# A modulated gMLP layer and SwiGLU feed-forward block with residual norms

A Trainium2 kernel in Tile, and a series of changes to it. Each change is traced through the code, then its result is given.

The kernel handles 2048 tokens in four blocks of 512: `v_part`, `us_part` and `y_part` form the gated spatial unit, and the `norm` of `y_part` adds `x`, normalises and stores the rows to `x1d`. Most matmul operands are split by `parts` into an F32R high part and a remainder, and three partial products are summed in PSUM. `ffn_in` and `ffn_out` form the feed-forward products from seven Winograd operands (A11, A12, A22, S1 to S4) kept in the DRAM tiles `hop` and `aop`. Apart from `const` and `small`, SBUF tiles come from pools that `phase` opens, each tag with a fixed number of slots, and PSUM has eight banks under the tag `ps`. Tile derives the waits that the data needs between engines and DMAs from the reads and writes in code order.

## The inputs

The reference program's inputs, by name, type and shape:

~~~text
x: float32 [1, 2048, 1024]
c: float32 [1, 1024]
mod_w: float32 [1, 1024, 6144]
mod_b: float32 [1, 6144]
ln1_g: float32 [1, 1024]
ln1_b: float32 [1, 1024]
ln2_g: float32 [1, 1024]
ln2_b: float32 [1, 1024]
ffn_w_in: float32 [1, 1024, 5632]
ffn_w_out: float32 [1, 2816, 1024]
gm_w_in: float32 [1, 1024, 2048]
gm_b_in: float32 [1, 2048]
gm_ln_g: float32 [1, 1024]
gm_ln_b: float32 [1, 1024]
gm_w_s: float32 [1, 8, 128, 128]
gm_b_s: float32 [1, 8, 128]
gm_w_out: float32 [1, 1024, 1024]
fox_w_in: float32 [0, 1024, 3088]
fox_b_f: float32 [0, 16]
fox_w_out: float32 [0, 1024, 1024]
sb_w_in: float32 [0, 1024, 3072]
sb_w_out: float32 [0, 1024, 1024]
cv_w_in: float32 [0, 1024, 2048]
cv_b_in: float32 [0, 2048]
cv_dw: float32 [0, 31, 1024]
cv_dw_b: float32 [0, 1024]
cv_ln_g: float32 [0, 1024]
cv_ln_b: float32 [0, 1024]
cv_w_out: float32 [0, 1024, 1024]
cv_b_out: float32 [0, 1024]
~~~

## The kernel

This version passes the check below.

~~~python
from contextlib import ExitStack
import concourse.bass as bass
import concourse.tile as tile
from concourse import mybir
from concourse.masks import make_identity
from concourse._compat import with_exitstack
F32 = mybir.dt.float32
F32R = mybir.dt.float32r
AF = mybir.ActivationFunctionType
ALU = mybir.AluOpType
P = 128
D = 1024
S = 2048
TB = 512
NB = S // TB
NT = TB // P
ND = D // P
NK = ND // 2
NP = 11
ALPHA = 2.0 ** 0.25
EPS = 1e-5
A_OF = {1: "A11", 2: "A12", 3: "S4", 4: "A22", 5: "S1", 6: "S2", 7: "S3"}
A_AT = {n: i for i, n in enumerate(("A11", "A12", "A22", "S1", "S2", "S3", "S4"))}
@with_exitstack
def gmlp_swiglu_layer(
    ctx: ExitStack,
    tc: tile.TileContext,
    x, xT, c, modwT, modb,
    wv, wu, wo, wf, wd,
    ws, bs, cols, bv, lnb, ln1g, ln1b, ln2g, ln2b,
    out,
):
    nc = tc.nc
    const = ctx.enter_context(tc.tile_pool(name="const", bufs=1))
    small = ctx.enter_context(tc.tile_pool(name="small", bufs=4))
    psum = ctx.enter_context(tc.tile_pool(name="psum", bufs=8, space=bass.MemoryType.PSUM))
    dram = ctx.enter_context(tc.tile_pool(name="dram", bufs=1, space=bass.MemoryType.DRAM))
    ROW, HALF, UNIT = ([P, D], F32), ([P, 512], F32), ([P, 2, 512], F32R)
    cur, n = {}, [0]
    def phase(side, **tags):
        st = ExitStack()
        for tag, (bufs, kind) in tags.items():
            n[0] += 1
            p = st.enter_context(tc.tile_pool(name=f"{tag}{n[0]}", bufs=bufs, side=side, reuse_waits="tile"))
            cur[tag] = (p, kind)
        return st
    def new(tag, name, kind=None):
        p, (shape, dt) = cur[tag][0], kind or cur[tag][1]
        return p.tile(shape, dt, tag=tag, name=name)
    lo, hi = slice(0, 512), slice(512, 1024)
    def add(o, a, b):
        nc.vector.tensor_tensor(out=o, in0=a, in1=b, op=ALU.add)
    def sub(o, a, b):
        nc.gpsimd.tensor_tensor(out=o, in0=a, in1=b, op=ALU.subtract)
    def bank(name):
        return psum.tile([P, 512], F32, tag="ps", name=name)
    def parts(src, name, tag):
        o = new(tag, name, UNIT)
        nc.scalar.copy(out=o[:, 0, :], in_=src)
        nc.vector.tensor_tensor(out=o[:, 1, :], in0=src, in1=o[:, 0, :].bitcast(F32), op=ALU.subtract)
        return o
    def load_w(src, name, tag="raw"):
        r = new(tag, f"{name}_raw")
        nc.sync.dma_start(out=r, in_=src)
        return [parts(r[:, h * 512 : (h + 1) * 512], f"{name}_{h}", "w") for h in range(2)]
    HL = ((0, 0), (0, 1), (1, 0))
    ident = const.tile([P, P], F32, name="ident")
    make_identity(nc, ident)
    ones = const.tile([P, P], F32, name="ones")
    nc.vector.memset(ones, 1.0)
    mhalf = const.tile([P, 1], F32, name="mhalf")
    nc.gpsimd.memset(mhalf, -0.5)
    modc = const.tile([P, 48], F32, name="modc")
    modbc = const.tile([P, 48], F32, name="modbc")
    nc.gpsimd.dma_start(out=modbc, in_=modb)
    colc = const.tile([P, 2 * ND], F32, name="colc")
    nc.gpsimd.dma_start(out=colc, in_=cols)
    def mod_col(k, d, plus, tag="late"):
        j = k * ND + d
        w = new(tag, f"modw{j}")
        nc.sync.dma_start(out=w, in_=modwT[j])
        nc.vector.scalar_tensor_tensor(
            out=w, in0=w, scalar=1.0, in1=env["cact"], op0=ALU.mult, op1=ALU.mult,
            accum_out=modc[:, j : j + 1],
        )
        nc.vector.tensor_scalar(
            modc[:, j : j + 1], modc[:, j : j + 1], modbc[:, j : j + 1], plus, ALU.add, ALU.add
        )
        return modc[:, j : j + 1]
    def mod_of(to, k, d, plus, tag="late"):
        def make():
            to[d] = mod_col(k, d, plus, tag)
        return make
    def bcast(vec, name, tag="late"):
        t = new(tag, name)
        nc.sync.dma_start(out=t, in_=vec.partition_broadcast(P))
        return t
    def spread(k, name):
        line = dram.tile([ND, P], F32, name=f"{name}_line")
        nc.sync.dma_start(out=line.rearrange("d p -> p d"), in_=modc[:, k * ND : (k + 1) * ND])
        t = new("late", name)
        nc.sync.dma_start(out=t, in_=line.rearrange("d p -> (d p)").partition_broadcast(P))
        return t
    def bn(r, st, q):
        nc.vector.bn_stats(out=st[:, q, :], in_=r[:, q * 512 : (q + 1) * 512])
    def norm_of(st, name):
        mv = small.tile([P, 2], F32, tag="mv", name=f"{name}_mv")
        nc.vector.bn_aggr(out=mv, in_=st)
        ve = small.tile([P, 1], F32, tag="ve", name=f"{name}_ve")
        nc.vector.tensor_scalar(ve, mv[:, 1:2], EPS, None, ALU.add)
        rs = small.tile([P, 1], F32, tag="rs", name=f"{name}_rs")
        nc.gpsimd.tensor_tensor(out=rs, in0=ve, in1=mhalf, op=ALU.pow)
        nw = small.tile([P, 1], F32, tag="nw", name=f"{name}_nw")
        nc.vector.scalar_tensor_tensor(out=nw, in0=rs, scalar=ve, in1=rs, op0=ALU.mult, op1=ALU.mult)
        nc.vector.tensor_scalar(nw, nw, -0.5, 1.5, ALU.mult, ALU.add)
        nc.vector.tensor_tensor(out=rs, in0=rs, in1=nw, op=ALU.mult)
        return mv[:, 0:1], rs
    def normalise(r, st, name):
        mu, rs = norm_of(st, name)
        nm = small.tile([P, 1], F32, tag="nm", name=f"{name}_nm")
        nc.vector.scalar_tensor_tensor(out=nm, in0=mu, scalar=-1.0, in1=rs, op0=ALU.mult, op1=ALU.mult)
        nc.scalar.activation(r, r, AF.Identity, bias=nm, scale=rs)
    def stats_tile(name, groups=2):
        return small.tile([P, groups, 6], F32, tag=f"st{groups}", name=f"{name}_st", bufs=20 if groups == 2 else 1)
    def ahead(makers, depth=2):
        made = [m() for m in makers[:depth]]
        def results():
            for i in range(len(makers)):
                if i + depth < len(makers):
                    made.append(makers[i + depth]())
                yield made[i]
        return results()
    def token_major(operands, nk, name, between=()):
        ps = [[bank(f"{name}_ps{t}{h}") for h in range(2)] for t in range(NT)]
        for k, (a, w) in enumerate(operands):
            for t in range(NT):
                for part, wpart in HL:
                    for h in range(2):
                        nc.tensor.matmul(
                            ps[t][h],
                            lhsT=a[:, part, t * P : (t + 1) * P],
                            rhs=w[h][:, wpart, :],
                            start=(k == 0 and part == 0 and wpart == 0),
                            stop=(k == nk - 1 and part == 1),
                        )
            for f in between[k :: nk]:
                f()
        return ps
    def feature_major(w, rhs, name):
        ps = bank(name)
        n = 0
        for d in range(ND):
            for wpart, part in HL:
                nc.tensor.matmul(
                    ps,
                    lhsT=w[d // 4][:, wpart, (d % 4) * P : (d % 4 + 1) * P],
                    rhs=rhs[d][:, part, :],
                    start=(n == 0),
                    stop=(n == 3 * ND - 1),
                )
                n += 1
        return ps
    x1d = [dram.tile([TB, D], F32, name=f"x1d{b}") for b in range(NB)]
    hop = [[[dram.tile([P, TB], F32, name=f"hop{o}_{k}_{sb}") for sb in range(2)] for k in range(NK)] for o in range(7)]
    aop = [[[dram.tile([P, TB], F32, name=f"aop{o}_{k}_{sb}") for sb in range(2)] for k in range(NP)] for o in range(7)]
    def start():
        cact = new("cact", "cact")
        nc.sync.dma_start(out=cact, in_=c.partition_broadcast(P))
        nc.scalar.activation(cact, cact, AF.Silu)
        env["cact"] = cact
    sh1, sc1, g1, sh2, sc2, g2 = ([None] * ND for _ in range(6))
    env = {}
    def setup_spatial():
        wm = new("bcv", "wm")
        nc.sync.dma_start(out=wm, in_=ws)
        wm3 = wm.rearrange("s (g t) -> s g t", t=P)
        nc.gpsimd.affine_select(
            out=wm3, in_=wm3,
            pattern=[[0, 8], [1, P]], compare_op=ALU.is_ge, fill=0.0, base=0, channel_multiplier=-1,
        )
        lb = new("raw", "lnb_bc")
        nc.sync.dma_start(out=lb, in_=lnb.partition_broadcast(P))
        bsr = new("raw", "bs_row")
        nc.sync.dma_start(out=bsr[0:1, :], in_=bs)
        tb = new("bcv", "tb")
        for q in range(2):
            ps = bank(f"tb_ps{q}")
            for i in range(4):
                g = 4 * q + i
                sl = slice(g * P, (g + 1) * P)
                nc.tensor.matmul(ps[:, i * P : (i + 1) * P], lhsT=lb[:, sl], rhs=wm[:, sl], start=True, stop=False)
                nc.tensor.matmul(ps[:, i * P : (i + 1) * P], lhsT=ones[0:1, :], rhs=bsr[0:1, sl], start=False, stop=True)
            nc.scalar.copy(out=tb[:, q * 512 : (q + 1) * 512], in_=ps)
        env["wm"], env["tb"] = wm, tb
    def v_operands(b, hT):
        def operands(d):
            if b == 0:
                sh1[d] = mod_col(0, d, 0.0, "first")
                sc1[d] = mod_col(1, d, 1.0, "first")
            r = new("xh" if b else "first", f"xT{b}_{d}", HALF)
            nc.sync.dma_start(out=r, in_=xT[d, :, b * TB : (b + 1) * TB])
            nc.vector.tensor_scalar(r, r, sc1[d], sh1[d], ALU.mult, ALU.add)
            hT.append(parts(r, f"hT{b}_{d}", "hT"))
            return hT[d], load_w(wv[d * P : (d + 1) * P, :], f"wv{b}_{d}", "raw" if b else "first")
        return ahead([lambda d=d: operands(d) for d in range(ND)])
    def v_part(b, operands, between):
        ps = token_major(operands, ND, f"v{b}", between)
        if b == 0:
            env["first"].close()
            env["mix"] = phase("left", yT=(8, UNIT), raw=(3, ROW), bcv=(3, ROW), vrow=(4, ROW))
            env["bv"] = bcast(bv, "bv_bc", "bcv")
        vh = [new("vrow", f"v{b}_{t}") for t in range(NT)]
        for t in range(NT):
            for h in range(2):
                sl = slice(h * 512, (h + 1) * 512)
                nc.vector.tensor_tensor(out=vh[t][:, sl], in0=ps[t][h], in1=env["bv"][:, sl], op=ALU.add)
            nc.scalar.activation(vh[t], vh[t], AF.Gelu)
        def norm(t):
            st = stats_tile(f"lnv{b}_{t}")
            for q in range(2):
                bn(vh[t], st, q)
            normalise(vh[t], st, f"lnv{b}_{t}")
        return vh, norm
    def us_part(b, hT, vh, norm, between, mods):
        u = [None] * ND
        yT = [None] * ND
        weights = ahead([lambda i=i: load_w(wu[i], f"wu{b}_{i}") for i in range(ND)], 1)
        if b == 0:
            setup_spatial()
        def u_tile(i):
            w = next(weights)
            p = feature_major(w, hT, f"u{b}_{i}_ps")
            u[i] = new("u", f"u{b}_{i}")
            nc.scalar.activation(u[i], p, AF.Gelu, bias=colc[:, i : i + 1])
        def s_tile(i):
            p = bank(f"s{b}_{i}_ps")
            ts_ = slice(i * P, (i + 1) * P)
            for t in range(NT):
                nc.tensor.matmul(
                    p[:, t * P : (t + 1) * P], lhsT=vh[t][:, ts_], rhs=env["wm"][:, ts_],
                    start=True, stop=True,
                )
            sv = new("sv", f"sv{b}_{i}")
            nc.vector.scalar_tensor_tensor(
                out=sv.rearrange("c (n t) -> c n t", t=P),
                in0=p.rearrange("c (n t) -> c n t", t=P),
                scalar=colc[:, ND + i : ND + i + 1],
                in1=env["tb"][:, ts_].unsqueeze(1).broadcast_to([P, NT, P]),
                op0=ALU.mult, op1=ALU.add,
            )
            nc.vector.tensor_tensor(out=sv, in0=sv, in1=u[i], op=ALU.mult)
            yT[i] = parts(sv, f"yT{b}_{i}", "yT")
        for i, step in enumerate("u0 n0 u1 n1 u2 n2 n3 u3 h u4 s0 s1 u5 s2 s3 u6 s4 s5 s6 u7 s7".split()):
            if i < len(mods):
                mods[i]()
            if step == "h":
                between()
            else:
                {"u": u_tile, "n": norm, "s": s_tile}[step[0]](int(step[1]))
        return yT
    def y_part(b, yT, following, between):
        operands = ahead([lambda i=i: (yT[i], load_w(wo[i * P : (i + 1) * P, :], f"wo{b}_{i}")) for i in range(ND)])
        ps = token_major(operands, ND, f"y{b}", between)
        following()
        rows = [new("late", f"r{b}_{t}") for t in range(NT)]
        last = b == NB - 1
        for r, p in zip(rows, ps):
            for q, sl in enumerate((lo, hi)):
                if last:
                    nc.vector.tensor_tensor(out=r[:, sl], in0=p[q], in1=env["g1"][:, sl], op=ALU.mult)
                else:
                    nc.scalar.copy(out=r[:, sl], in_=p[q])
        def norm(t):
            r = rows[t]
            xt = new("h3" if last else "late", f"x{b}_{t}")
            row = b * TB + t * P
            nc.sync.dma_start(out=xt, in_=x[row : row + P, :])
            if not last:
                nc.vector.tensor_tensor(out=r, in0=r, in1=env["g1"], op=ALU.mult)
            nc.vector.scalar_tensor_tensor(out=r, in0=xt, scalar=ALPHA, in1=r, op0=ALU.mult, op1=ALU.add)
            st = stats_tile(f"ln1_{b}_{t}")
            for q in range(2):
                bn(r, st, q)
            normalise(r, st, f"ln1_{b}_{t}")
            nc.gpsimd.tensor_tensor(out=r, in0=r, in1=env["ln1g"], op=ALU.mult)
            e = nc.vector if last else nc.gpsimd
            e.tensor_tensor(out=r, in0=r, in1=env["ln1b"], op=ALU.add)
            nc.sync.dma_start(out=x1d[b][t * P : (t + 1) * P, :], in_=r)
        return rows, norm
    def h2_part(b, i, cols_of, tag):
        sb = b // 2
        def store(n, src):
            nc.sync.dma_start(out=hop[A_AT[n]][i][sb], in_=src)
        pair = new(tag, f"h2_{b}_{i}", ROW)
        h = [pair[:, lo], pair[:, hi]]
        for q, r in enumerate(h):
            d = i + q * NK
            p = bank(f"h2T{b}_{d}_ps")
            for t in range(NT):
                nc.tensor.transpose(p[:, t * P : (t + 1) * P], cols_of(t, q), ident)
            nc.scalar.activation(r, p, AF.Identity, bias=sh2[d], scale=sc2[d])
        if b % 2 == 0:
            store("A11", h[0])
            store("A12", h[1])
        else:
            pair = new(tag, f"h2a1_{b}_{i}", ROW)
            for q, n in enumerate(("A11", "A12")):
                nc.sync.dma_start(out=pair[:, q * 512 : (q + 1) * 512], in_=hop[A_AT[n]][i][sb])
            a11, a12, a21, a22 = pair[:, lo], pair[:, hi], *h
            store("A22", a22)
            nc.gpsimd.tensor_tensor(out=a22, in0=a21, in1=a22, op=ALU.add)
            sub(a21, a11, a21)
            sub(a11, a22, a11)
            sub(a12, a12, a11)
            for n, src in (("S1", a22), ("S2", a11), ("S3", a21), ("S4", a12)):
                store(n, src)
    def a_operands(r0, r1, name):
        a11, a21, a12, a22 = r0[0], r0[1], r1[0], r1[1]
        s = [new("s", f"{name}_s{i}") for i in range(4)]
        nc.gpsimd.tensor_tensor(out=s[0], in0=a21, in1=a22, op=ALU.add)
        nc.gpsimd.tensor_tensor(out=s[2], in0=a11, in1=a21, op=ALU.subtract)
        nc.gpsimd.tensor_tensor(out=s[1], in0=s[0], in1=a11, op=ALU.subtract)
        nc.gpsimd.tensor_tensor(out=s[3], in0=a12, in1=s[1], op=ALU.subtract)
        return {"A11": a11, "A12": a12, "A22": a22, "S1": s[0], "S2": s[1], "S3": s[2], "S4": s[3]}
    def load_ops(sb, names):
        def tag_of(n, k):
            return "late" if n in ("A22", "S3") or (n == "S4" and k > 1) else "ops" + n
        out = {}
        for n in names:
            out[n] = []
            for k in range(NK):
                t = new("h3" if sb else "s" if n in ("S3", "A22") else "hr", f"h2{n}r_{sb}_{k}", HALF)
                nc.sync.dma_start(out=t, in_=hop[A_AT[n]][k][sb])
                out[n].append(parts(t, f"h2{n}_{sb}_{k}", tag_of(n, k)))
        return out
    def ffn_in(sb, ops, between={}):
        def product(ps, w, a, first):
            for k in range(NK):
                for wpart, part in HL:
                    nc.tensor.matmul(
                        ps, lhsT=w[:, wpart, k * P : (k + 1) * P], rhs=a[k][:, part, :],
                        start=(first and k == 0 and wpart == 0 and part == 0),
                        stop=(k == NK - 1 and wpart == 1),
                        skip_group_check=True,
                    )
        B = {}
        def weight(fp, pr, gu):
            nm = f"f{sb}_{fp}{'gu'[gu]}"
            if pr == 1:
                b1, b2 = new("raw2", f"{nm}_b1"), new("raw2", f"{nm}_b2")
                nc.sync.dma_start(out=b1, in_=wf[fp, gu, :, :D])
                nc.sync.dma_start(out=b2, in_=wf[fp, gu, :, D:])
                B[gu] = b1[:, lo], b1[:, hi], b2[:, lo], b2[:, hi]
            b11, b12, b21, b22 = B[gu]
            if pr == 5:
                sub(b11, b12, b11)
            elif pr == 6:
                sub(b11, b22, b11)
            elif pr == 7:
                sub(b12, b22, b12)
            elif pr == 4:
                sub(b21, b21, b11)
            return parts({2: b21, 3: b22, 4: b21, 7: b12}.get(pr, b11), f"{nm}_w{pr}", "w")
        order = (1, 2, 5, 6, 7, 4, 3)
        weights = ahead([
            lambda fp=fp, pr=pr, gu=gu: weight(fp, pr, gu) for fp in range(NP) for pr in order for gu in range(2)
        ], 4)
        for fp in range(NP):
            X, Y, Z, c1, u1, u2 = {}, {}, {}, {}, {}, {}
            for pr in order:
                for gu in range(2):
                    nm = f"f{sb}_{fp}{'gu'[gu]}"
                    w = next(weights)
                    a = ops[A_OF[pr]]
                    if pr == 1:
                        X[gu] = bank(f"{nm}_X")
                        product(X[gu], w, a, True)
                        c1[gu] = new("c", f"{nm}_c1")
                        nc.scalar.copy(out=c1[gu], in_=X[gu])
                    elif pr == 2:
                        Y[gu] = bank(f"{nm}_Y")
                        product(Y[gu], w, a, True)
                        nc.vector.tensor_tensor(out=c1[gu], in0=Y[gu], in1=c1[gu], op=ALU.add)
                    elif pr == 6:
                        product(X[gu], w, a, False)
                        u1[gu] = new("c", f"{nm}_u1")
                        nc.scalar.copy(out=u1[gu], in_=X[gu])
                    elif pr == 5:
                        Z[gu] = bank(f"{nm}_Z")
                        product(Z[gu], w, a, True)
                    elif pr == 7:
                        product(X[gu], w, a, False)
                        u2[gu] = new("c", f"{nm}_u2")
                        nc.scalar.copy(out=u2[gu], in_=X[gu])
                        nc.vector.tensor_tensor(out=u2[gu], in0=Z[gu], in1=u2[gu], op=ALU.add)
                    elif pr == 4:
                        product(X[gu], w, a, False)
                    elif pr == 3:
                        product(Z[gu], w, a, False)
                        nc.vector.tensor_tensor(out=u1[gu], in0=Z[gu], in1=u1[gu], op=ALU.add)
                if (fp, pr) in between:
                    between[fp, pr]()
            for cc in (c1, u2, u1):
                nc.scalar.activation(cc[0], cc[0], AF.Silu)
                nc.vector.tensor_tensor(out=cc[0], in0=cc[0], in1=cc[1], op=ALU.mult)
            a21 = new("c", f"a21_{sb}_{fp}")
            nc.scalar.activation(a21, X[0], AF.Silu)
            nc.vector.tensor_tensor(out=a21, in0=X[1], in1=a21, op=ALU.mult)
            for n, src in a_operands((c1[0], a21), (u1[0], u2[0]), f"aop{sb}_{fp}").items():
                nc.sync.dma_start(out=aop[A_AT[n]][fp][sb], in_=src)
    def residual(b, t, r, cs, st, scaled=False):
        xt = new("xr", f"xr{b}_{t}_{cs.start}")[:, : cs.stop - cs.start]
        nc.sync.dma_start(out=xt, in_=x1d[b][t * P : (t + 1) * P, cs])
        if not scaled:
            nc.gpsimd.tensor_tensor(out=r[:, cs], in0=r[:, cs], in1=env["g2"][:, cs], op=ALU.mult)
        nc.vector.scalar_tensor_tensor(out=r[:, cs], in0=xt, scalar=ALPHA, in1=r[:, cs], op0=ALU.mult, op1=ALU.add)
        if (b, t) == (NB - 1, NT - 1):
            for c in range(cs.start, cs.stop, 256):
                nc.vector.bn_stats(out=st[:, c // 256, :], in_=r[:, c : c + 256])
        else:
            bn(r, st, cs.start // 512)
    def finish(b, t, r, st, e):
        row = b * TB + t * P
        if e is None:
            mu, rs = norm_of(st, f"ln2_{b}_{t}")
            for cs in (lo, hi):
                nc.vector.scalar_tensor_tensor(
                    out=r[:, cs], in0=r[:, cs], scalar=mu, in1=env["ln2g"][:, cs], op0=ALU.subtract, op1=ALU.mult
                )
                nc.vector.scalar_tensor_tensor(
                    out=r[:, cs], in0=r[:, cs], scalar=rs, in1=env["ln2b"][:, cs], op0=ALU.mult, op1=ALU.add
                )
                nc.sync.dma_start(out=out[row : row + P, cs], in_=r[:, cs])
        else:
            normalise(r, st, f"ln2_{b}_{t}")
            nc.gpsimd.tensor_tensor(out=r, in0=r, in1=env["ln2g"], op=ALU.mult)
            e.tensor_tensor(out=r, in0=r, in1=env["ln2b"], op=ALU.add)
            nc.sync.dma_start(out=out[row : row + P, :], in_=r)
    prs = [(sb, p) for sb in range(2) for p in range(NT)]
    chain = [None] * NP
    def right(pr, k, tag="w"):
        nm = f"wd{pr}_{k}"
        def load(q, cs):
            t = new("ld", f"{nm}_{q}{cs.start}")
            nc.sync.dma_start(out=t, in_=wd[(2 * k + q) * P : (2 * k + q + 1) * P, cs])
            return t
        if pr == 1:
            t = load(0, lo)
        elif pr == 2:
            t = load(1, lo)
        elif pr == 5:
            t = chain[k] = new("chain", f"chain{k}")
            b11 = load(0, lo)
            sub(t, load(0, hi), b11)
        elif pr == 6:
            t = chain[k]
            sub(t, load(1, hi), t)
        elif pr == 3:
            t = load(1, hi)
        elif pr == 7:
            t = load(1, hi)
            sub(t, t, load(0, hi))
        else:
            t = chain[k]
            sub(t, load(1, lo), t)
        return parts(t, f"{nm}_w", tag)
    def left(pr, k, sb, tag="w", ld="ld"):
        t = new(ld, f"al{pr}_{k}{sb}")
        nc.sync.dma_start(out=t, in_=aop[A_AT[A_OF[pr]]][k][sb])
        return parts(t, f"alw{pr}_{k}{sb}", tag)
    def mm(ps, a, w, p, k, first, cs=slice(0, 512)):
        for part, wpart in HL:
            nc.tensor.matmul(
                ps[:, cs], lhsT=a[:, part, p * P : (p + 1) * P], rhs=w[:, wpart, cs],
                start=(first and part == 0 and wpart == 0), stop=(k == NP - 1 and part == 1),
                skip_group_check=True,
            )
    def ffn_out():
        both = phase("left", acc1=(8, ROW), chain=(NP, HALF), late=(3, ROW), xr=(4, HALF), w2=(5, UNIT), ld2=(3, HALF))
        over = phase("left", acc0=(8, ROW))
        r1 = [new("acc1", f"o1_{sb}{p}") for sb, p in prs]
        r0 = [new("acc0", f"o0_{sb}{p}") for sb, p in prs]
        st0 = [stats_tile(f"ln2_{2 * sb}_{p}") for sb, p in prs]
        st1 = [stats_tile(f"ln2_{2 * sb + 1}_{p}", 4 if (sb, p) == prs[-1] else 2) for sb, p in prs]
        def operands(pr, k):
            return right(pr, k, "fin" if pr == 4 else "w"), [left(pr, k, sb, ("w", "w2")[sb], ("ld", "ld2")[sb]) for sb in range(1 if pr == 4 else 2)]
        def evacuate(pr, i, ps):
            c11, c12, c21, c22 = r0[i][:, lo], r0[i][:, hi], r1[i][:, lo], r1[i][:, hi]
            to = {2: c11, 5: c22, 3: c12, 1: c11, 6: c12, 7: c22}
            if pr in (2, 5, 3):
                nc.scalar.copy(out=to[pr], in_=ps)
            elif pr != 4:
                add(to[pr], ps, to[pr])
            else:
                nc.vector.tensor_tensor(out=c21, in0=ps, in1=env["g2"][:, lo], op=ALU.mult)
        def finishing(pr, i):
            sb, p = prs[i]
            if pr == 6:
                residual(2 * sb, p, r0[i], lo, st0[i])
            elif pr == 7:
                residual(2 * sb, p, r0[i], hi, st0[i])
                finish(2 * sb, p, r0[i], st0[i], nc.vector)
            elif pr == 4:
                residual(2 * sb + 1, p, r1[i], hi, st1[i])
        steps = [(pr, k) for pr in (2, 5, 3, 1, 6, 7, 4) for k in range(NP)]
        wl = []
        for (pr, k), (w, a) in zip(steps, ahead([lambda pr=pr, k=k: operands(pr, k) for pr, k in steps], 3)):
            on = prs[:NT] if pr == 4 else prs
            if pr == 4:
                wl.append(w)
            if k == 0 and pr in (2, 5, 1):
                ps = [bank(f"o{pr}_{i}") for i in range(8)]
            for i, (sb, p) in enumerate(on):
                mm(ps[i], a[sb], w, p, k, first=(k == 0 and pr in (2, 5, 1)))
            if pr == 5 and k == 0:
                env["g2"] = spread(5, "g2_bc")
                env["ln2g"] = bcast(ln2g, "ln2g_bc")
                env["ln2b"] = bcast(ln2b, "ln2b_bc")
            if k < 8:
                finishing(pr, k)
            if pr == 7 and k == 7:
                over.close()
                over = phase("left", fin=(NP, UNIT))
            if k == NP - 1:
                if pr == 4:
                    al = [left(4, k, 1, *(("w2", "ld2") if k < 5 else ("w", "ld"))) for k in range(NP)]
                for i in range(len(on)):
                    evacuate(pr, i, ps[i])
        for p in range(NT):
            residual(1, p, r1[p], lo, st1[p], True)
            finish(1, p, r1[p], st1[p], nc.vector)
        for p in range(NT):
            i = NT + p
            for cs in (lo,) if p < NT - 1 else (slice(0, 256), slice(256, 512)):
                for k in range(NP):
                    mm(ps[i], al[k], wl[k], p, k, first=False, cs=cs)
                nc.vector.tensor_tensor(out=r1[i][:, cs], in0=ps[i][:, cs], in1=env["g2"][:, cs], op=ALU.mult)
                residual(3, p, r1[i], cs, st1[i], True)
            finish(3, p, r1[i], st1[i], [nc.vector, nc.gpsimd, None, None][p])
        over.close()
        both.close()
    late = phase("left", late=(12, ROW))
    mix = phase("left", w=(7, UNIT), cact=(1, ROW))
    env["first"] = phase("left", first=(17, ROW))
    early = phase("right", hT=(8, UNIT), u=(5, HALF), xh=(2, HALF), sv=(2, HALF))
    start()
    hT = []
    operands = v_operands(0, hT)
    rows, norm = None, None
    for b in range(NB):
        before = [lambda t=t: norm(t) for t in range(NT)] if rows else []
        if b == 1:
            before += [mod_of(sc2, 4, d, 1.0) for d in range(ND)]
        vh, vnorm = v_part(b, operands, before)
        def between():
            if rows:
                for i in range(NK):
                    h2_part(b - 1, i, lambda t, q: rows[t][:, (i + q * NK) * P : (i + q * NK + 1) * P], "late")
        mods = []
        if b == 0:
            mods = [mod_of(g1, 2, d, 1.0, "vrow") for d in range(ND)]
        elif b == 2:
            mods = [mod_of(g2, 5, d, 1.0) for d in range(ND)]
        yT = us_part(b, hT, vh, vnorm, between, mods)
        hT, ops, nxt = [], {}, []
        def following():
            if b < NB - 1:
                nxt.append(v_operands(b + 1, hT))
            else:
                ops.update(load_ops(0, ("A11", "A12")))
        if b == NB - 1:
            early.close()
            first = phase("right", opsA11=(4, UNIT), opsA12=(4, UNIT), raw2=(4, ROW), hr=(2, HALF))
        before = []
        if b == 0:
            env["g1"] = spread(2, "g1_bc")
            env["ln1g"] = bcast(ln1g, "ln1g_bc")
            env["ln1b"] = bcast(ln1b, "ln1b_bc")
            before = [mod_of(sh2, 3, d, 0.0) for d in range(ND)]
        rows, norm = y_part(b, yT, following, before)
        operands = nxt and nxt[0]
    env["mix"].close()
    mix.close()
    rest = phase(
        "left", s=(4, HALF), opsS4=(2, UNIT), opsS2=(4, UNIT), h3=(4, ROW), c=(8, HALF), w=(6, UNIT), opsS1=(4, UNIT),
    )
    def tail(i):
        x1 = new("h3", f"x1c_{i}", ([P, NT, 2, P], F32))
        src = x1d[NB - 1].rearrange("(t p) (q k d) -> p t q k d", p=P, q=2, d=P)
        for t in range(NT):
            nc.sync.dma_start(out=x1[:, t], in_=src[:, t, :, i, :])
        h2_part(NB - 1, i, lambda t, q: x1[:, t, q, :], "h3")
    ops.update(load_ops(0, ("S1", "S2")))
    between = {(i + 2, 1): lambda i=i: tail(i) for i in range(NK)}
    between[0, 1] = lambda: (ops.update(load_ops(0, ("S3", "A22"))), norm(0), norm(1))
    between[0, 2] = lambda: (norm(2), norm(3), ops.update(load_ops(0, ("S4",))))
    ffn_in(0, ops, between)
    ops = load_ops(1, ("A11", "A12", "S1", "S2", "S3", "A22", "S4"))
    ffn_in(1, ops)
    first.close()
    rest.close()
    late.close()
    most = phase("right", ld=(9, HALF), w=(10, UNIT))
    ffn_out()
    most.close()
def kernel(**inputs):
    import numpy as np
    import concourse.bacc as bacc
    from concourse.bass_utils import run_bass_kernel_spmd
    f = {k: np.asarray(v) for k, v in inputs.items()}
    x = f["x"][0]
    w_in = f["gm_w_in"][0]
    cols = lambda v: v.reshape(ND, P).T
    wf = f["ffn_w_in"][0].reshape(2, NK, P, 2, NP, 2, P).transpose(4, 3, 2, 0, 5, 1, 6)
    arrays = {
        "x": x,
        "xT": x.T.reshape(ND, P, S),
        "c": f["c"][0],
        "modwT": f["mod_w"][0].T.reshape(48, P, D),
        "modb": f["mod_b"][0].reshape(48, P).T,
        "wv": w_in[:, D:],
        "wu": w_in[:, :D].reshape(ND, P, ND, P).transpose(2, 1, 0, 3).reshape(ND, P, D),
        "wo": f["gm_w_out"][0],
        "wf": wf.reshape(NP, 2, P, 2 * D),
        "wd": f["ffn_w_out"][0],
        "ws": f["gm_w_s"][0].transpose(2, 0, 1).reshape(P, D),
        "bs": f["gm_b_s"][0].reshape(1, D),
        "cols": np.concatenate([cols(f["gm_b_in"][0, :D]), cols(f["gm_ln_g"][0])], axis=1),
        "bv": f["gm_b_in"][0, D:],
        "lnb": f["gm_ln_b"][0],
        "ln1g": f["ln1_g"][0],
        "ln1b": f["ln1_b"][0],
        "ln2g": f["ln2_g"][0],
        "ln2b": f["ln2_b"][0],
    }
    arrays = {f"in_{k}": np.ascontiguousarray(v) for k, v in arrays.items()}
    nc = bacc.Bacc("TRN2", target_bir_lowering=False, num_devices=1)
    args = [
        nc.dram_tensor(k, v.shape, mybir.dt.from_np(v.dtype), kind="ExternalInput").ap()
        for k, v in arrays.items()
    ]
    args.append(nc.dram_tensor("out_x", (S, D), F32, kind="ExternalOutput").ap())
    with tile.TileContext(nc, schedule_with_timeline_sim=True) as tc:
        gmlp_swiglu_layer(tc, *args)
    r = run_bass_kernel_spmd(nc, [arrays], core_ids=[0])
    return r.results[0]["out_x"].reshape(1, S, D)
~~~

## The check

Each version is built for the chip and then run in the instruction-level simulator with its race detector on. The run must end, and the outputs must be finite and agree with the reference within bounds. A version can fail by a data race (a PSUM bank conflict among them), a semaphore race, a deadlock, NaN or inf, wrong values, a read of memory that it has not written, or a refusal by the build. The simulator fills memory that was never written with NaN and refuses most reads of bytes that still belong to an earlier tile. Tile gives a tile its slot at its first write; tiles of one tag take their slots in the order in which the code first writes them, while other ready work may be reordered; a deadlock over slots is found when the kernel is built.

## Change 1, to the kernel above

~~~diff
--- before.py
+++ after.py
@@ -165,8 +165,13 @@
     aop = [[[dram.tile([P, TB], F32, name=f"aop{o}_{k}_{sb}") for sb in range(2)] for k in range(NP)] for o in range(7)]
     def start():
         cact = new("cact", "cact")
-        nc.sync.dma_start(out=cact, in_=c.partition_broadcast(P))
-        nc.scalar.activation(cact, cact, AF.Silu)
+        for cs in (lo, hi):
+            row = new("u", f"c{cs.start}", ([1, 512], F32))
+            nc.sync.dma_start(out=row, in_=c[cs].unsqueeze(0))
+            nc.scalar.activation(row, row, AF.Silu)
+            ps = bank(f"cact_ps{cs.start}")
+            nc.tensor.matmul(ps, lhsT=ones[0:1, :], rhs=row, start=True, stop=True)
+            nc.vector.tensor_copy(out=cact[:, cs], in_=ps)
         env["cact"] = cact
     sh1, sc1, g1, sh2, sc2, g2 = ([None] * ND for _ in range(6))
     env = {}
~~~

The change has `start` load `c` as two one-row tiles of tag `u`, apply Silu there, and spread each half over the partitions of `cact` by a matmul with `ones` and a copy from PSUM. Two things are to be checked: whether each matmul puts its `row` unchanged on all 128 partitions of `cact`, and whether the `u` slots and `bank` tiles come free for their later users.

`row` has shape `[1, 512]`, and the load from `c[cs].unsqueeze(0)` writes all 512 elements before Silu rewrites them. With `lhsT=ones[0:1, :]` the contraction runs over one partition and the output is 128 by 512: entry (m, n) is 1.0 · row[0, n]. 512 fp32 columns fill one 2 KiB bank, and `start=True` makes the matmul overwrite its elements, as the Trainium skill states under "PSUM — Partial Sum Buffer". The two copies fill columns 0–511 and 512–1023 of `cact`, so `in1=env["cact"]` in `mod_col` reads only written bytes.

`early` opens `u` with 5 slots before `start()` runs. The two rows leave three, and of u0 to u4, which are live at once, two take the rows' slots. Those are released by two matmuls that wait only for the load, Silu and `ones`. `start` uses 2 of the 8 banks. The first `v0` matmul needs `hT[0]`, which needs `sc1[0]`, which needs `cact` and so both copies out of those banks. All 8 banks can then go to `token_major`.

Verdict: it passes the check.

Result: the version passed the check.

## Change 2, to the kernel above

~~~diff
--- before.py
+++ after.py
@@ -270,22 +270,31 @@
                     nc.vector.tensor_tensor(out=r[:, sl], in0=p[q], in1=env["g1"][:, sl], op=ALU.mult)
                 else:
                     nc.scalar.copy(out=r[:, sl], in_=p[q])
+        xts = {}
+        def load_x(t):
+            xts[t] = new("h3" if last else "late", f"x{b}_{t}")
+            row = b * TB + t * P
+            nc.sync.dma_start(out=xts[t], in_=x[row : row + P, :])
+        def added(t):
+            r = rows[t]
+            load_x(t)
+            if not last:
+                nc.vector.tensor_tensor(out=r, in0=r, in1=env["g1"], op=ALU.mult)
+            nc.vector.scalar_tensor_tensor(out=r, in0=xts[t], scalar=ALPHA, in1=r, op0=ALU.mult, op1=ALU.add)
         def norm(t):
             r = rows[t]
-            xt = new("h3" if last else "late", f"x{b}_{t}")
-            row = b * TB + t * P
-            nc.sync.dma_start(out=xt, in_=x[row : row + P, :])
             if not last:
-                nc.vector.tensor_tensor(out=r, in0=r, in1=env["g1"], op=ALU.mult)
-            nc.vector.scalar_tensor_tensor(out=r, in0=xt, scalar=ALPHA, in1=r, op0=ALU.mult, op1=ALU.add)
+                added(t)
             st = stats_tile(f"ln1_{b}_{t}")
             for q in range(2):
                 bn(r, st, q)
             normalise(r, st, f"ln1_{b}_{t}")
             nc.gpsimd.tensor_tensor(out=r, in0=r, in1=env["ln1g"], op=ALU.mult)
-            e = nc.vector if last else nc.gpsimd
+            e = nc.gpsimd if not last else nc.vector
             e.tensor_tensor(out=r, in0=r, in1=env["ln1b"], op=ALU.add)
             nc.sync.dma_start(out=x1d[b][t * P : (t + 1) * P, :], in_=r)
+        if last:
+            return rows, (added, norm)
         return rows, norm
     def h2_part(b, i, cols_of, tag):
         sb = b // 2
@@ -592,8 +601,13 @@
         h2_part(NB - 1, i, lambda t, q: x1[:, t, q, :], "h3")
     ops.update(load_ops(0, ("S1", "S2")))
     between = {(i + 2, 1): lambda i=i: tail(i) for i in range(NK)}
-    between[0, 1] = lambda: (ops.update(load_ops(0, ("S3", "A22"))), norm(0), norm(1))
-    between[0, 2] = lambda: (norm(2), norm(3), ops.update(load_ops(0, ("S4",))))
+    added, norm = norm
+    at = {}
+    at[1] = [lambda: ops.update(load_ops(0, ("S3",))), lambda: ops.update(load_ops(0, ("A22",))), lambda: added(0), lambda: added(1)]
+    at[2] = [lambda: added(2), lambda: added(3), lambda: norm(0), lambda: norm(1)]
+    at[5] = [lambda: ops.update(load_ops(0, ("S4",)))]
+    at[6] = [lambda: norm(2), lambda: norm(3)]
+    between.update({(0, pr): lambda v=v: [f() for f in v] for pr, v in at.items()})
     ffn_in(0, ops, between)
     ops = load_ops(1, ("A11", "A12", "S1", "S2", "S3", "A22", "S4"))
     ffn_in(1, ops)
~~~

The change splits the last block's `norm` into `added` and `norm`, and spreads these calls and the loads of S3, A22 and S4 over more steps of `ffn_in`. Two things are to be checked: whether each `added(t)` precedes its `norm(t)` and both precede the `x1d` reads in `tail`, and whether the `late` slots that A22 and S4 need can be freed by `norm` without a cycle.

`order = (1, 2, 5, 6, 7, 4, 3)` fixes the steps of fp 0. After pr 1 come `added(0)` and `added(1)`; after pr 2 come `added(2)`, `added(3)`, `norm(0)` and `norm(1)`; after pr 6 come `norm(2)` and `norm(3)`. `added, norm = norm` unpacks the pair that block 3 returns, and each index occurs once for `added` and once for `norm`. `tail` stands at fp 2 to 5, so all four stores to `x1d` precede its reads in code, and Tile makes the reads wait.

`late` has 12 slots. The last reader of `g1` is the evacuation of block 3, so `ln1g`, `ln1b` and four rows hold 6. S3 takes four of the other 6 and A22 two. The two remaining A22 tiles use slots freed by `norm(0)` and `norm(1)`; the two `late` tiles of S4 use those of `norm(2)` and `norm(3)`. `added` writes `x` into `h3` (4 slots) and in SBUF `norm` writes only `small` tiles and the row, so neither needs a `late` slot or a product. Ready norms may pass the waiting copies, and no circle closes.

Verdict: it passes the check.

Result: the version passed the check.

## Change 3, on top of change 2

~~~diff
--- before.py
+++ after.py
@@ -165,8 +165,13 @@
     aop = [[[dram.tile([P, TB], F32, name=f"aop{o}_{k}_{sb}") for sb in range(2)] for k in range(NP)] for o in range(7)]
     def start():
         cact = new("cact", "cact")
-        nc.sync.dma_start(out=cact, in_=c.partition_broadcast(P))
-        nc.scalar.activation(cact, cact, AF.Silu)
+        for cs in (lo, hi):
+            row = new("u", f"c{cs.start}", ([1, 512], F32))
+            nc.sync.dma_start(out=row, in_=c[cs].unsqueeze(0))
+            nc.scalar.activation(row, row, AF.Silu)
+            ps = bank(f"cact_ps{cs.start}")
+            nc.tensor.matmul(ps, lhsT=ones[0:1, :], rhs=row, start=True, stop=True)
+            nc.vector.tensor_copy(out=cact[:, cs], in_=ps)
         env["cact"] = cact
     sh1, sc1, g1, sh2, sc2, g2 = ([None] * ND for _ in range(6))
     env = {}
@@ -332,15 +337,13 @@
         nc.gpsimd.tensor_tensor(out=s[3], in0=a12, in1=s[1], op=ALU.subtract)
         return {"A11": a11, "A12": a12, "A22": a22, "S1": s[0], "S2": s[1], "S3": s[2], "S4": s[3]}
     def load_ops(sb, names):
-        def tag_of(n, k):
-            return "late" if n in ("A22", "S3") or (n == "S4" and k > 1) else "ops" + n
         out = {}
         for n in names:
             out[n] = []
             for k in range(NK):
                 t = new("h3" if sb else "s" if n in ("S3", "A22") else "hr", f"h2{n}r_{sb}_{k}", HALF)
                 nc.sync.dma_start(out=t, in_=hop[A_AT[n]][k][sb])
-                out[n].append(parts(t, f"h2{n}_{sb}_{k}", tag_of(n, k)))
+                out[n].append(parts(t, f"h2{n}_{sb}_{k}", ("opsS4" if n == "S4" and k < 2 else "late") if n in ("S3", "A22", "S4") else "ops" + n))
         return out
     def ffn_in(sb, ops, between={}):
         def product(ps, w, a, first):
~~~

The change builds `cact` from two one-row Silu tiles, broadcast by matmuls with `ones`, and replaces `tag_of` in `load_ops` by an inline expression. Two things are to be checked: whether the `u` tiles and PSUM banks in `start` carry both halves of `c` to every partition of `cact`, and whether the inline expression gives each operand a tag with enough slots in the open phases.

Each `row` is 1 by 512, filled by one load and passed through Silu. The product with `ones[0:1, :]` sums over a single partition, so all 128 output partitions receive 1.0 · row[0, n]. One half fills one bank, and the copies fill both halves of `cact`. The rows take 2 of 5 `u` slots and release them at their matmuls, before u0 to u4 need all five. The 2 banks are empty before the first `v0` matmul, since its `hT[0]` depends on `cact` through `sc1[0]`.

The inline expression sends S3 and A22 to `late`, S4 to `opsS4` for k 0 and 1 and to `late` for k 2 and 3, and every other name to `"ops" + n`. That is 4 tiles in each 4-slot pool, 2 in `opsS4` and 10 in `late`, which has 12. At sb 0, `ln1g`, `ln1b` and four rows hold 6 of those; 6 operands fit at once, and four more take slots freed by `norm`. `norm` writes no new `late` tile. At sb 1, slots come free with the fp 10 matmuls, which precede that `load_ops` and need nothing from it.

Verdict: it passes the check.

Result: the version passed the check.

## Change 4, to the kernel above

This one passes the check and is taken as given; later changes start from it.

~~~diff
--- before.py
+++ after.py
@@ -331,7 +331,7 @@
             for k in range(NK):
                 t = new("h3" if sb else "s" if n in ("S3", "A22") else "hr", f"h2{n}r_{sb}_{k}", HALF)
                 nc.sync.dma_start(out=t, in_=hop[A_AT[n]][k][sb])
-                out[n].append(parts(t, f"h2{n}_{sb}_{k}", tag_of(n, k)))
+                out[n].append(parts(t, f"h2{n}_{sb}_{k}", ("opsS4" if n == "S4" and k < 2 else "late") if n in ("S3", "A22", "S4") else "ops" + n))
         return out
     def ffn_in(sb, ops, between={}):
         def product(ps, w, a, first):
~~~

## Change 5, on top of change 4

~~~diff
--- before.py
+++ after.py
@@ -270,14 +270,21 @@
                     nc.vector.tensor_tensor(out=r[:, sl], in0=p[q], in1=env["g1"][:, sl], op=ALU.mult)
                 else:
                     nc.scalar.copy(out=r[:, sl], in_=p[q])
+        xts = {}
+        def load_x(t):
+            xts[t] = new("h3" if last else "late", f"x{b}_{t}")
+            row = b * TB + t * P
+            nc.sync.dma_start(out=xts[t], in_=x[row : row + P, :])
+        def added(t):
+            r = rows[t]
+            load_x(t)
+            if not last:
+                nc.vector.tensor_tensor(out=r, in0=r, in1=env["g1"], op=ALU.mult)
+            nc.vector.scalar_tensor_tensor(out=r, in0=xts[t], scalar=ALPHA, in1=r, op0=ALU.mult, op1=ALU.add)
         def norm(t):
             r = rows[t]
-            xt = new("h3" if last else "late", f"x{b}_{t}")
-            row = b * TB + t * P
-            nc.sync.dma_start(out=xt, in_=x[row : row + P, :])
             if not last:
-                nc.vector.tensor_tensor(out=r, in0=r, in1=env["g1"], op=ALU.mult)
-            nc.vector.scalar_tensor_tensor(out=r, in0=xt, scalar=ALPHA, in1=r, op0=ALU.mult, op1=ALU.add)
+                added(t)
             st = stats_tile(f"ln1_{b}_{t}")
             for q in range(2):
                 bn(r, st, q)
@@ -323,8 +330,6 @@
         nc.gpsimd.tensor_tensor(out=s[3], in0=a12, in1=s[1], op=ALU.subtract)
         return {"A11": a11, "A12": a12, "A22": a22, "S1": s[0], "S2": s[1], "S3": s[2], "S4": s[3]}
     def load_ops(sb, names):
-        def tag_of(n, k):
-            return "late" if n in ("A22", "S3") or (n == "S4" and k > 1) else "ops" + n
         out = {}
         for n in names:
             out[n] = []
~~~

The change moves the load of `x` and the residual addition of `y_part` into `load_x` and `added`, called from `norm` under `if not last`, and deletes `tag_of`. Two things are to be checked: whether `load_ops` gives each operand its tag without `tag_of`, and whether every `rows[t]`, in each block, has received its `x` term once before `bn` reads it.

The call in `load_ops` already reads `("opsS4" if n == "S4" and k < 2 else "late") if n in ("S3", "A22", "S4") else "ops" + n` in the version it starts from. It was the only place that used `tag_of`, so deleting the helper leaves every tag as it is.

`added` makes, through `load_x`, the only load of `x` and holds the only `scalar=ALPHA, in1=r` addition in `y_part`. Its sole call is `added(t)` under `if not last:` in `norm`. For b 0, 1 and 2 each row therefore gets its term once, before `bn`. For b 3 `last` is true: the evacuation writes r = g1 · y, and `between[0, 1]` and `between[0, 2]` call `norm(0)` to `norm(3)`, which skip the addition. `bn` and `normalise` then work on g1 · y alone instead of ALPHA · x + g1 · y.

Those rows go to `x1d[3]`, from which `tail` builds the feed-forward operands and `residual` takes its skip term. All bytes are written and ordered, so the numbers are finite, but output rows 1536 to 2047 lack `x` and are wrong.

Verdict: it gives wrong values.

Result: the version gave wrong values.

~~~text
output 0 (1, 2048, 1024): relative error 6.121e-02 (under 2e-2 is asked for); farthest at (0, 1538, 667): 11.902549743652344 for 6.699435234069824
~~~
